# A change to a kernel

A Trainium2 kernel in raw Bass. Each change is traced through the code before it is run; then its result is given, and at the end why.

## The inputs

From the reference program:

~~~python
D_MODEL = 1024
BATCH = 1
SEQ = 256
DEPTH = 1
GRID_W = 64
D_MIX = D_MODEL
D_CONV = D_MIX // 2
D_ATTN = D_MIX - D_CONV
HEAD_DIM = 64
N_HEADS = D_ATTN // HEAD_DIM
CONV_WIDTH = 31
NA_ROWS = 8
NA_COLS = 16
D_FF = -(-8 * D_MODEL // (3 * 256)) * 256
D_IN = 2 * D_CONV + 3 * D_ATTN
EPS = 1e-6
DEPTH_2 = 2
CHUNK = 64
ATTN_WIDTH = D_MODEL // 2
ATTN_HEADS = ATTN_WIDTH // HEAD_DIM
ROPE_DIM = HEAD_DIM // 4
ROPE_THETA = 500000.0
IDX_HEADS = 4
IDX_DIM = 64
IDX_SCALE = (IDX_DIM ** -0.5) * (IDX_HEADS ** -0.5)
TOPK_MAX = 256
QBLOCK = 64
CONV_WIDTH_2 = D_MODEL // 2
CONV_GROUPS = 8
CONV_K = 3
N_BRANCH = 2
MLP_HIDDEN = 4 * D_MODEL
PROJ_SIZES = (ATTN_WIDTH, ATTN_WIDTH, ATTN_WIDTH, IDX_HEADS * IDX_DIM, IDX_DIM, IDX_HEADS,
              CONV_WIDTH_2, CONV_WIDTH_2, CONV_WIDTH_2, N_BRANCH * D_MODEL)
IN_COLS = sum(PROJ_SIZES)
_drawn_inputs = setup_inputs
def setup_inputs(seed=0):
    out = dict(first_inputs(seed))
    for name, value in second_inputs(seed + 1).items():
        if name != "x":
            out[name + "_2"] = value
    return out
def setup_inputs(seed=0):
    import zlib
    import numpy as np
    out = dict(_drawn_inputs(seed))
    spreads = {}
    factors = {'q_norm_g': 5.871,
     'k_norm_g': 7.095,
     'conv_ln_g': 2.86,
     'conv_ln_b': 3.057,
     'norm_final_2': 23.686,
     'rpb': 7.03,
     'norm2_g': 4.217,
     'norm_mix_2': 3.178,
     'norm_mlp_2': 9.408}
    for name, (base, spread) in spreads.items():
        noise = np.random.default_rng([zlib.crc32(name.encode()), seed]).standard_normal(out[name].shape)
        drawn = base * np.exp(spread * noise) if base else spread * noise
        out[name] = __import__('jax').numpy.asarray(drawn.astype(out[name].dtype))
    for name, factor in factors.items():
        out[name] = (out[name] * factor).astype(out[name].dtype)
    return out
~~~

## The kernel

This version passes the check below. Parts that the changes do not touch are left out, as marked.

~~~python
from contextlib import ExitStack, contextmanager
import numpy as np
import concourse.bass as bass
from concourse import mybir
F32 = mybir.dt.float32
F32R = mybir.dt.float32r
ALU = mybir.AluOpType
ACT = mybir.ActivationFunctionType
AX_X = mybir.AxisListType.X
P = 128
D = 1024
T = 256
NT = T // P
KD = D // P
HEADS, DH = 8, 64
DA = HEADS * DH
KA = DA // P
# ... lines 18 to 44 left out
L_CONV, L_ATTN, L_MIX, L_MLP = 22, 26, 30, 34
# ... lines 46 to 48 left out
IDXW = CB0 - IQ0
L_TOKEN_COLS = [IQ0, 0, DA, 2 * DA]
L_COLS = [CC0, CC0 + 256, CH0, CH0 + 256, CB0, CB0 + 256] + [G0 + COLS * i for i in range(8)]
A_COLS = [512, 0, 768, 256]
A_TOKEN_COLS = [1024, 1536, 2048]
A_OUT_ROWS = [2, 3, 0, 1]
# ... lines 55 to 61 stand in the diff
L_FEAT = L_CONV - L_FIRST
POOL_LINKS = 23
SHIFTS = 4
SHIFT_CH = P // SHIFTS
TAP_SETS = (TAPS + SHIFTS - 1) // SHIFTS
SHIFTED = SHIFTS * (TAP_SETS - 1) + T
GROUPS = KA * SHIFTS
# ... lines 69 to 74 left out
class Unit:
# ... lines 76 to 79 left out
    def upto(self, back=0):
        return self.st - back + 1 + RING * self.turns
class Chain:
    def __init__(self, eng, sem):
        self.eng, self.sem, self.n, self.run = eng, sem, 0, 0
    def link(self, ins):
        self.n += 1
        ins.then_inc(self.sem, 1)
        self.eng.wait_ge(self.sem, self.n + self.run)
    def link_apart(self, ins, scratch):
        self.link(ins)
# ... lines 91 to 99 left out
def build(nc, d):
# ... lines 101 to 111 left out
    with ExitStack() as ctx:
        def sb(name, shape, dt=F32):
            return ctx.enter_context(nc.sbuf_tensor(name, shape, dt))
        def sem(name):
            return ctx.enter_context(nc.semaphore(name))
# ... lines 117 to 121 left out
        uhl = sb("uhl", [P, KD, 2 * T], F32R)
        mhi = sb("mhi", [P, KD, T], F32R)
        mlo = sb("mlo", [P, KD, T], F32R)
        big = sb("big", [P, 16, T])
# ... lines 126 to 128 left out
        qT = sb("qT", [P, KA, T])
        kT = sb("kT", [P, KA, T])
        prob = sb("prob", [P, 2, NT * T])
        wk = sb("wk", [P, NT, T])
        cu = sb("cu", [P, KA, T + 2 * PAD + 1])
        y = sb("y", [P, KA, T])
        cB = sb("cB", [P, KA, T])
# ... lines 136 to 152 left out
        rnb = sb("rnb", [P, T])
# ... lines 154 to 162 left out
        uhi, ulo = uhl[:, :, 0:T], uhl[:, :, T:2 * T]
# ... lines 164 to 169 left out
        cC = qtok[:].rearrange("p a (b t) -> p (a b) t", t=T)
        cH = ktok[:].rearrange("p a (b t) -> p (a b) t", t=T)
        lnsq, lne, lnz = cC, cH, cC
# ... lines 173 to 177 left out
        spread = big[:].rearrange("p a b -> p (a b)")[:, HEADS * BIAS_ROW:HEADS * BIAS_ROW + HALF_GROUPS * SHIFTED]
        shifted = spread.rearrange("p (r x) -> p r x", r=HALF_GROUPS)
        mask32 = itmp[:, 0, 0:SHIFT_CH]
        crow = qtok[0:DVE_SETS * SHIFTS * KA, 0, 0:P]
        rq = itmp[:, 2, 0:16]
        kcol = itmp[:, 1, 0:DVE_SETS * SHIFTS * KA]
        kst = [v.rearrange("p a b -> p (a b)").rearrange("p (g r m) -> p g r m", g=TAP_SETS, r=2)
               for v in (cB[:, 0:2, :], cB[:, 2:4, :], wk[:], rtmp[:])]
        mlp_h = [xn[:, 0, :], xn[:, 1, :], xn[:, 2, :]]
        bias_run = big[:].rearrange("p a b -> p (a b)")[:, 0:HEADS * BIAS_ROW].rearrange("p (h x) -> p h x", h=HEADS)
        acc = [ctx.enter_context(nc.psum_tensor(f"acc{i}", [P, 512], F32)) for i in range(4)]
        wide = [ctx.enter_context(nc.psum_tensor(f"wide{i}", [P, 2, 512], F32)) for i in range(2)]
        col = [wide[i // 2][:, i % 2, :] for i in range(4)]
        S_BANK, T_BANK, O_BANK = (acc[0], acc[1]), acc[2], acc[3]
        MU, VAR, CONV_BANK = col[1], col[2], (acc[2], acc[3], col[2], col[0])
        landed = [sem(f"landed{i}") for i in range(RING)]
        w_hi = sem("w_hi")
        w_lo = sem("w_lo")
        used = sem("used")
# ... lines 197 to 210 left out
        acc_ok = sem("acc_ok")
        x_new = sem("x_new")
        sq_done = sem("sq_done")
        sd_done = sem("sd_done")
        u_ps = sem("u_ps")
        u_hi = sem("u_hi")
# ... lines 217 to 222 stand in the diff
        rb_sb = sem("rb_sb")
        glu = sem("glu")
        qsq = sem("qsq")
        qss = sem("qss")
        qsd = sem("qsd")
        qk_tok = sem("qk_tok")
        rope_tok = sem("rope_tok")
        qk_ps = sem("qk_ps")
# ... lines 231 to 267 left out
        merge_rd = sem("merge_rd")
# ... lines 269 to 285 left out
        def unit_size(layer, j):
            if layer and j < 2:
                return KD // 2 * IDXW
            return KA * COLS if layer and L_CONV <= j < L_MIX else UNIT
        def a_unit(j, turns=0):
            return Unit(j, turns)
        def l_unit(l, j, turns=0):
            return Unit(A_UNITS + j, L_UNITS // RING * l + turns)
        def rotate(eng, link, v, nh, tmp):
            x1, x2 = v[:, :, :, 0:ROPE_HALF], v[:, :, :, ROPE_HALF:2 * ROPE_HALF]
            cos = rope[:, :, 0:ROPE_HALF].unsqueeze(2).broadcast_to([P, NT, nh, ROPE_HALF])
            sin = rope[:, :, ROPE_HALF:2 * ROPE_HALF].unsqueeze(2).broadcast_to([P, NT, nh, ROPE_HALF])
            x1c, x2s, x2c, x1s = (tmp[:, r, 0:NT * nh * ROPE_HALF].rearrange("p (t h r) -> p t h r", t=NT, h=nh)
                                  for r in range(4))
            eng.tensor_tensor(x1c, x1, cos, ALU.mult)
            eng.tensor_tensor(x2s, x2, sin, ALU.mult)
            eng.tensor_tensor(x2c, x2, cos, ALU.mult)
            link(eng.tensor_tensor(x1s, x1, sin, ALU.mult))
            eng.tensor_tensor(x1, x1c, x2s, ALU.subtract)
            return eng.tensor_tensor(x2, x2c, x1s, ALU.add)
# ... lines 306 to 309 left out
        def quarter_bank(i, c, layer):
            pair = ((acc[0], col[2]), (acc[2], col[3]), (acc[1], col[0] if layer else acc[0]),
                    (acc[3], col[1] if layer else acc[2]))[i]
# ... lines 313 to 315 left out
        def feature_count(k, f):
            return chunk_count(k, 1 + 2 * (f // 4), f % 4)
        def bias(t, h):
            first = bias_run[:, h, (GRID_ROWS - 2 - 2 * t) * RPB_COLS:(GRID_ROWS - 2 - 2 * t) * RPB_COLS + 1]
            return bass.AP(tensor=first.tensor, offset=first.offset, ap=[first.ap[0], [RPB_COLS, GRID_ROWS], [1, GRID_W]])
        def mid(buf, s):
# ... lines 322 to 327 stand in the diff
            return T if first_block(a) else P * (t + 1)
        block = ctx.enter_context(nc.Block())
        @block.sync
        def _(sp):
            def load(u, src, size=UNIT, free=...):
                free = u if free is ... else free
                if free is not None and not (isinstance(u.turns, int) and u.st < RING):
                    sp.wait_ge(w_lo, free.upto(RING))
                dst = raw[:, u.slot, 0:size].rearrange("p (k n) -> p k n", n=src.shape[-1])
                sp.dma_start(dst, src).then_inc(landed[u.slot], 16)
# ... lines 338 to 342 left out
            sp.dma_start(into[:, 0:KD // 2, :], first[:, 0:KD // 2, :]).then_inc(half_in, 16)
            sp.dma_start(into[:, KD // 2:KD, :], first[:, KD // 2:KD, :]).then_inc(landed[0], 16)
# ... lines 345 to 353 left out
            def taps_of(w, n):
                return bass.AP(tensor=d["params"].tensor, offset=(G_N + w * KA) * P,
                               ap=[[SHIFTS * KA * P, n], [SHIFT_CH, GROUPS], [1, SHIFT_CH]])
            for j in range(1, A_OUT):
# ... lines 358 to 362 left out
                if j == 1:
# ... lines 364 to 366 left out
                    sp.dma_start(crow, d["params"][G_N:G_N + DVE_SETS * SHIFTS * KA, :]).then_inc(taps_in, 16)
# ... lines 368 to 396 left out
            with sp.Fori(0, LAYERS) as l:
                def of(w):
                    return w[:, bass.ds(l, 1)].rearrange("p l k n -> p (l k) n")
                for j in range(L_CONV):
                    h, at = j % 2, (L_TOKEN_COLS[j // 2] if j < L_FIRST else L_COLS[j - L_FIRST])
                    if j < L_FIRST:
                        n = IDXW if j < 2 else DA
                        load(l_unit(l, j), of(w_in2)[:, 4 * h:4 * h + 4, at:at + n], KD // 2 * n,
# ... lines 405 to 407 left out
                for at, w in ((L_CONV, w_conv2), (L_ATTN, w_attn2)):
                    for i in range(4):
                        load(l_unit(l, at + i), of(w)[:, :, COLS * i:COLS * i + COLS], KA * COLS)
# ... lines 411 to 418 left out
            sp.wait_ge(w_lo, A_UNITS + LAYERS * L_UNITS - 2)
# ... lines 420 to 425 left out
        def _(pe):
# ... lines 427 to 430 left out
            def token_half(u, h, banks, n=DA, k=None, between=None):
                wh, wl = (w[:, u.buf, 0:KD // 2 * n].rearrange("p (k n) -> p k n", n=n) for w in (whi, wlo))
                pe.wait_ge(w_hi, u.upto())
                for t in range(NT):
                    for f in range(4):
# ... lines 436 to 438 left out
                        pe.matmul(banks[t][:, 0:n], uhi[:, 4 * h + f, tok], wh[:, f, :], start=h == 0 and f == 0, stop=False)
                        pe.matmul(banks[t][:, 0:n], ulo[:, 4 * h + f, tok], wh[:, f, :], start=False, stop=False)
                    if t == 0 and between:
                        between()
                pe.wait_ge(w_lo, u.upto())
                for t in range(NT):
                    for f in range(4):
                        mm = pe.matmul(banks[t][:, 0:n], uhi[:, 4 * h + f, t * P:t * P + P], wl[:, f, :],
                                       start=False, stop=h == 1 and f == 3)
                mm.then_inc(used, 1)
            def col_features(u, bank, hi_in, lo_in, kc=KD, between=None):
                for c in range(COLS // P):
                    for k in range(kc):
                        cs = slice(c * P, c * P + P)
                        mm = mm3(bank[:, c * T:c * T + T], whi_v(u)[:, k, cs], wlo_v(u)[:, k, cs],
                                 hi_in[:, k, :], lo_in[:, k, :], k == 0, k == kc - 1)
                    if c == 0 and between:
                        between()
                mm.then_inc(used, 1)
            def wide_high(u, n, c, f):
                pe.matmul(col[2 * n + c][:], whi_v(u)[:, f, c * P:c * P + P], uhl[:, f, :], start=f == 0, stop=False)
            def wide_low(u, n):
                pe.wait_ge(w_lo, u.upto())
                for c in range(COLS // P):
                    for f in range(KD):
                        mm = pe.matmul(col[2 * n + c][:, 0:T], wlo_v(u)[:, f, c * P:c * P + P], uhl[:, f, 0:T],
                                       start=False, stop=f == KD - 1)
                mm.then_inc(used, 1)
            def wide_features(u, n, between=None):
                pe.wait_ge(w_hi, u.upto())
                for c in range(COLS // P):
                    for f in range(KD):
                        wide_high(u, n, c, f)
                    if c == 0 and between:
                        between()
                wide_low(u, n)
            def wide_features_after(k, u, n):
                pe.wait_ge(w_hi, u.upto())
# ... lines 477 to 485 left out
            def col_features_after(k, u, bank, ready=None):
# ... lines 487 to 498 left out
                mm.then_inc(used, 1)
# ... lines 500 to 509 left out
            def rows(u, hi_in, lo_in, start, stop):
                rows_half(u, 0, hi_in, lo_in, start, stop)
                rows_half(u, 1, hi_in, lo_in, start, stop).then_inc(used, 1)
# ... lines 513 to 525 left out
            def last_rows(parts, k=None, ready=None, layer=False):
                for i, (t, h) in enumerate(QUARTERS):
                    tok, cs = slice(t * P, t * P + P), slice(h * 512, h * 512 + 512)
                    for n, (u, hi_in, lo_in) in enumerate(parts):
# ... lines 530 to 534 left out
                        if i == 3:
                            mm.then_inc(used, 1)
# ... lines 537 to 550 left out
            def parameter_transposes():
                pe.wait_ge(par_in, 16)
                pe.transpose(col[0][:, 0:G_N], grow[0:G_N, :], ident[0:G_N, 0:G_N]).then_inc(par_ps, 1)
            def tap_transposes():
# ... lines 555 to 557 left out
                pe.transpose(col[2][:, P:P + n], crow, ident[0:n, 0:n]).then_inc(kx_ps, 1)
            def turn(tok, n):
                for b in range(2):
# ... lines 561 to 565 left out
                    tr.then_inc(qk_ps, 1)
# ... lines 567 to 583 left out
            def turn_probs(a, h):
# ... lines 585 to 588 left out
                elif h >= 1:
# ... lines 590 to 614 left out
            def first_half(h):
                if h:
                    pe.wait_ge(w_lo, 1)
# ... lines 618 to 629 left out
            for j in range(A_OUT):
                u = a_unit(j)
                if 0 < j < 4:
                    pe.wait_ge(w_lo, u.upto())
                if j in (4, 6):
                    pe.wait_ge(fevac, j - 2)
                if j == 8:
                    pe.wait_ge(evac, 1)
# ... lines 638 to 641 left out
                if j == 0:
                    col_features_after(0, u, col[0], first_half)
                elif j < 4:
                    col_features(u, col[j % 4], uhi, ulo)
                else:
                    n = j // 2 % 2
                    token_half(u, j % 2, col[2 * n:2 * n + 2], between=first_scores if j == A_OUT - 1 else None)
                if j == 0:
                    tap_transposes()
                if j == 1:
                    spread_rn(col[3], 1)
# ... lines 653 to 663 left out
            for p in range(HEADS // 2):
                if p + 1 < HEADS // 2:
                    score_pair(0, p + 1)
                pe.wait_ge(evac, A_TOKENS - 1 if p == 0 else A_TOKENS)
# ... lines 668 to 674 left out
                elif p == 2:
                    pe.wait_ge(conv_sb, KA)
                    for c in range(KA):
                        mm = pe.matmul(MU[:, 0:T], ones[:], y[:, c, :], start=c == 0, stop=c == KA - 1)
                    mm.then_inc(ln_mu, 1)
                else:
                    pe.wait_ge(ln_sq, 2)
                    for c in range(KA):
                        mm = pe.matmul(VAR[:, 0:T], ones[:], lnsq[:, c, :], start=c == 0, stop=c == KA - 1)
# ... lines 684 to 687 left out
            pe.wait_ge(w_lo, u.upto())
            pe.wait_ge(o_lo, 2)
            rows_half(u, 0, mhi[:, 2 * r:2 * r + 2, :], mlo[:, 2 * r:2 * r + 2, :], True, False)
            value_pair(0, HEADS // 2 - 1)
            rows_half(u, 1, mhi[:, 2 * r:2 * r + 2, :], mlo[:, 2 * r:2 * r + 2, :], True, False,
                      lambda: pe.wait_ge(o_lo, HEADS // 2)).then_inc(used, 1)
            u, r = a_unit(A_OUT + 1), A_OUT_ROWS[1]
            pe.wait_ge(w_lo, u.upto())
            rows(u, mhi[:, 2 * r:2 * r + 2, :], mlo[:, 2 * r:2 * r + 2, :], False, False)
            def conv_rows(i):
                pe.wait_ge(w_lo, a_unit(A_OUT + 2 + i).upto())
                pe.wait_ge(c_lo, i + 1)
            last_rows([(a_unit(A_OUT + 2), mhi[:, 0:2, :], mlo[:, 0:2, :]),
                       (a_unit(A_OUT + 3), mhi[:, 2:4, :], mlo[:, 2:4, :])], 1, conv_rows)
            wide_features_after(1, a_unit(A_FF), 0)
            wide_features(a_unit(A_FF + 1), 1, lambda: spread_rn(acc[3], 2))
            pe.wait_ge(rb_sb, 2)
            def ff_block(q, turns, start):
                gate, up, down = (a_unit(A_FF + 2 + 3 * q + r, turns) for r in range(3))
                pe.wait_ge(ff_g, 2 * turns + q + 1)
                wide_features(gate, 0)
                pe.wait_ge(ff_ok, 2 * turns + q + 1)
                wide_features(up, 1)
                pe.wait_ge(w_lo, down.upto())
                pe.wait_ge(ff_lo, 2 * turns + q + 1)
                rows(down, mid(mhi, q), mid(mlo, q), start, False)
# ... lines 714 to 716 left out
                for q in range(2):
                    ff_block(q, i, False)
            pe.wait_ge(w_lo, a_unit(A_UNITS - 1).upto())
            pe.wait_ge(ff_lo, FF_BLOCKS)
            last_rows([(a_unit(A_UNITS - 1), mid(mhi, 0), mid(mlo, 0))], 2, layer=True)
            for l in range(LAYERS):
# ... lines 723 to 741 stand in the diff
                        pe.wait_ge(idx_tok, 2 * l + 2)
                        for c in range(2):
                            for t in range(NT):
                                pe.transpose(acc[0][:, c * T + t * P:c * T + t * P + P],
                                             iqtok[:, t, c * P:c * P + P], ident[:])
                        for t in range(NT):
# ... lines 748 to 768 left out
                        h = j - 14
                        if h % 2 == 1 and h + 1 < HEADS:
                            score_pair(1 + l, (h + 1) // 2)
                        turn_probs(1 + l, h)
                        if h % 2 == 0 and h >= 2:
                            value_pair(1 + l, h // 2 - 1)
                for i in range(4):
                    u = l_unit(l, L_CONV + i)
                    pe.wait_ge(w_lo, u.upto())
                    pe.wait_ge(fevac, A_FEATURES + L_FEAT * l + min(13 + i, L_FEAT))
                    if i == 0:
                        pe.wait_ge(c_lo, 3 + l)
                    col_features(u, col[i], mhi[:, 0:KA, :], mlo[:, 0:KA, :], KA)
                    if i == 0:
                        value_pair(1 + l, HEADS // 2 - 1)
                for i in range(4):
                    u = l_unit(l, L_ATTN + i)
                    pe.wait_ge(w_lo, u.upto())
                    pe.wait_ge(merge_rd, 8 * l + i + 1)
                    if i == 0:
                        pe.wait_ge(o_lo, HEADS // 2 * (2 + l))
                    col_features(u, col[i], mhi[:, KA:KD, :], mlo[:, KA:KD, :], KA)
                for i in range(4):
                    u = l_unit(l, L_MIX + i)
                    pe.wait_ge(w_lo, u.upto())
                    pe.wait_ge(g_lo, 4 * l + i + 1)
                    if i < 2:
                        rows(u, uhi[:, 2 * i:2 * i + 2, :], ulo[:, 2 * i:2 * i + 2, :], i == 0, False)
                last_rows([(l_unit(l, L_MIX + 2), uhi[:, 4:6, :], ulo[:, 4:6, :]),
                           (l_unit(l, L_MIX + 3), uhi[:, 6:8, :], ulo[:, 6:8, :])], 3 + 2 * l)
                u = l_unit(l, L_MLP)
                wide_features_after(3 + 2 * l, u, 0)
                def block(q, turns, done, start=False):
                    up, down = l_unit(l, L_MLP + 1 + 2 * (q % 3), turns), l_unit(l, L_MLP + 2 + 2 * (q % 3), turns)
                    wide_features(up, (1 + q) % 2)
                    pe.wait_ge(w_lo, down.upto())
                    pe.wait_ge(ff_lo, done + 1)
                    rows(down, mid(mhi, q % 3), mid(mlo, q % 3), start, False)
# ... lines 807 to 812 left out
                pe.wait_ge(w_lo, l_unit(l, L_UNITS - 1).upto())
                pe.wait_ge(ff_lo, FF_BLOCKS + MLP_BLOCKS * l + MLP_BLOCKS)
                last_rows([(l_unit(l, L_UNITS - 1), mid(mhi, 0), mid(mlo, 0))],
                          4 + 2 * l if l + 1 < LAYERS else None, layer=True)
        @block.scalar
        def _(act):
            chain = Chain(act, act_chain)
            def split(u, size=UNIT):
                act.wait_ge(landed[u.slot], u.landed)
                if not (isinstance(u.turns, int) and u.st < SPLIT):
                    act.wait_ge(used, u.upto(SPLIT))
                act.activation(whi[:, u.buf, 0:size], raw[:, u.slot, 0:size], ACT.Copy).then_inc(w_hi, 1)
# ... lines 825 to 829 left out
            def raw_hi(k, gain, at, middle=None, layer=False):
                for i, (t, h) in enumerate(QUARTERS):
                    if i == 2 and middle:
                        middle()
                    for c in range(4):
# ... lines 835 to 837 left out
                        act.activation(uhi[:, f, t * P:t * P + P], quarter_bank(i, c, layer), ACT.Copy,
                                       scale=gain[:, at + f:at + f + 1]).then_inc(u_hi, 1)
            def squares(k):
# ... lines 841 to 845 left out
                for t in range(NT):
                    junk = xnt[:, t, :] if isinstance(k, int) and k == 0 else big[:, 4 * t:4 * t + 4, :].rearrange("p a b -> p (a b)")
# ... lines 848 to 851 left out
            def spread_rn(bank, count):
                act.wait_ge(rb_ps, count)
                act.activation(rnb[:], bank[:, 0:T], ACT.Copy).then_inc(rb_sb, 1)
# ... lines 855 to 859 left out
            def copy_probs(a, h):
# ... lines 861 to 863 left out
                if first_block(a):
                    act.activation(prob[:, h % 2, :], t_bank(a, h)[:], ACT.Copy).then_inc(p_T, 1)
                else:
                    act.activation(prob[:, h % 2, 0:T], T_BANK[:, 0:T], ACT.Copy)
                    act.activation(prob[:, h % 2, T + P:2 * T], T_BANK[:, T + P:2 * T], ACT.Copy).then_inc(p_T, 1)
            def o_split(a, p):
                act.wait_ge(o_ps, HEADS * a + 2 * p + 2)
                act.activation(mhi[:, KA + p, :], O_BANK[:, 0:T], ACT.Copy).then_inc(o_hi, 1)
            def evacuate_tokens(u, n, dst):
                act.wait_ge(used, u.upto())
                for t in range(NT):
                    out = act.activation(dst[:, t, :], col[2 * (n % 2) + t][:], ACT.Copy, scale=rn[:, t:t + 1])
                out.then_inc(evac, 1)
            def copy_turned(a, n, dst, gain=1.0):
                for b in range(2):
                    act.wait_ge(qk_ps, 4 * a + 2 * n + b + 1)
                    act.activation(dst[:, 2 * b:2 * b + 2, :], acc[2 * n + b][:].rearrange("p (c t) -> p c t", c=2),
                                   ACT.Copy, scale=gain).then_inc(qk_T, 1)
            act.dma_start(grow[0:G_N, :], d["params"][0:G_N, :]).then_inc(par_in, 16)
            def parameters():
                act.wait_ge(par_ps, 1)
                act.activation(gcol[:], col[0][:, 0:G_N], ACT.Copy).then_inc(par_sb, 1)
                act.activation(qg[:], col[0][:, G_QG:G_QG + 1], ACT.Copy, scale=SCALE).then_inc(par_sb, 1)
                act.wait_ge(par_sb, 2)
            def split_half(h):
                cs = slice(h * UNIT // 2, h * UNIT // 2 + UNIT // 2)
                act.wait_ge((half_in, landed[0])[h], 16)
                act.activation(whi[:, 0, cs], raw[:, 0, cs], ACT.Copy).then_inc((half_hi, w_hi)[h], 1)
# ... lines 892 to 900 left out
            for j in range(A_OUT):
                u = a_unit(j)
                n = (j - 6) // 2
                if j == 6 or j == 8:
                    act.wait_ge(evac, j // 2 - 2)
# ... lines 906 to 916 left out
                if j == 0:
                    act.wait_ge(kx_ps, 1)
                    act.activation(kx[:], col[2][:, 0:TAP_SETS * GROUPS], ACT.Copy).then_inc(kx_sb, 1)
                    act.activation(kcol, col[2][:, P:P + DVE_SETS * SHIFTS * KA], ACT.Copy).then_inc(kx_sb, 1)
                elif j in (1, 3):
                    if j == 1:
                        spread_rn(col[3], 1)
                    act.wait_ge(fevac, j)
                    act.activation(vtok[:, 0, :], vtok[:, 0, :], ACT.Sigmoid).then_inc(sig, 1)
                elif j in (5, 7, 9):
# ... lines 927 to 949 left out
            for c in range(KA):
# ... lines 951 to 954 left out
            for p in range(2):
                act.wait_ge(c_ok, p + 1)
                act.activation(mhi[:, 2 * p:2 * p + 2, :], y[:, 2 * p:2 * p + 2, :], ACT.Copy).then_inc(c_hi, 1)
# ... lines 958 to 965 left out
            def ff_gate(q, count, gate):
                act.wait_ge(used, gate.upto())
                act.activation(ff_e[q].rearrange("p (c t) -> p c t", c=2), wide[0][:, :, T:2 * T], ACT.Copy).then_inc(ff_b, 1)
                act.wait_ge(ff_g, count)
                act.activation(ff_h[q], ff_e[q], ACT.Sigmoid).then_inc(ff_act, 1)
            def ff_up(q, up):
                act.wait_ge(used, up.upto())
                act.activation(ff_e[1 - q].rearrange("p (c t) -> p c t", c=2), wide[1][:, :, T:2 * T], ACT.Copy).then_inc(ff_c, 1)
            def ff_split(h, s, count):
                act.wait_ge(ff_ok, count)
                act.activation(mid(mhi, s), h.rearrange("p (c t) -> p c t", c=2), ACT.Copy).then_inc(ff_hi, 1)
# ... lines 977 to 989 left out
            with act.Fori(0, LAYERS) as l:
# ... lines 991 to 998 left out
                for j in range(L_CONV):
# ... lines 1000 to 1006 left out
                    if j == 4:
                        act.wait_ge(idx_ps, l + 1)
                        act.activation(iqT, acc[0][:].rearrange("p (c t) -> p c t", c=2), ACT.Copy).then_inc(idx_T, 1)
                        act.activation(ikT, acc[1][:, 0:T], ACT.Copy).then_inc(idx_T, 1)
                    if j == 5:
                        act.wait_ge(lgt_ps, l + 1)
                        for h in range(IDX_HEADS):
                            act.activation(big[:, 2 * h:2 * h + 2, :], acc[h][:].rearrange("p (t k) -> p t k", t=NT),
# ... lines 1015 to 1020 left out
                        o_split(1 + l, (j - 17) // 2)
                    if j == 1:
                        act.wait_ge(used, u.upto())
                        for t in range(NT):
                            act.activation(iqtok[:, t, :], col[2 + t][:, 0:256], ACT.Copy, scale=rn[:, t:t + 1])
                            act.activation(iktok[:, t, 0:64], col[2 + t][:, 256:320], ACT.Copy, scale=rn[:, t:t + 1])
                            out = act.activation(iw[:, t, :], col[2 + t][:, 320:IDXW], ACT.Copy, scale=rni[:, t:t + 1])
# ... lines 1028 to 1033 stand in the diff
                    if j >= 14:
                        copy_probs(1 + l, j - 14)
                for j in range(L_CONV, L_MLP):
                    if j < L_MLP - 1:
                        split(l_unit(l, j + 2), unit_size(True, j + 2))
                    if j == L_CONV:
                        o_split(1 + l, 3)
                        act.wait_ge(fevac, A_FEATURES + L_FEAT * l + L_FEAT)
                    if j < L_MIX:
                        f = 2 * (j - L_CONV) + (KD if j < L_ATTN else -KD)
                        act.activation(big[:, f:f + 2, :], big[:, f:f + 2, :], ACT.Sigmoid).then_inc(gate_ok, 1)
                    if j > L_ATTN and j <= L_MIX:
                        i = j - L_ATTN - 1
                        act.wait_ge(merge_rd, 8 * l + 4 + i + 1)
                        act.activation(uhi[:, 2 * i:2 * i + 2, :], big[:, 2 * i:2 * i + 2, :], ACT.Copy).then_inc(g_hi, 1)
                raw_hi(3 + 2 * l, lg, LG_MLP)
                done = FF_BLOCKS + MLP_BLOCKS * l
                def low_half(s, n, up):
                    act.wait_ge(used, up.upto())
                    act.activation(mlp_h[s].rearrange("p (c t) -> p c t", c=2), wide[n][:, :, T:2 * T], ACT.Copy).then_inc(ff_act, 1)
# ... lines 1054 to 1073 left out
        def _(dve):
            chain = Chain(dve, dve_chain)
            link = chain.link
            def split(u, size=UNIT):
                dve.wait_ge(w_hi, u.upto())
                dve.tensor_tensor(wlo[:, u.buf, 0:size], raw[:, u.slot, 0:size], whi[:, u.buf, 0:size].bitcast(F32),
                                  ALU.subtract).then_inc(w_lo, 1)
            def residual(k, i, unit, scaled):
# ... lines 1082 to 1084 left out
                else:
                    dve.wait_ge(used, unit.upto())
                xq = x[:, t, h * 512:h * 512 + 512]
                if scaled:
                    add = dve.scalar_tensor_tensor(xq, acc[2 * t + h][:], rn[:, t:t + 1], xq, ALU.mult, ALU.add)
                else:
                    add = dve.tensor_tensor(xq, acc[2 * t + h][:], xq, ALU.add)
                add.then_inc(x_new, 1)
            def raw_norm(k, gain, at, unit, scaled, middle=None, layer=False):
                def lo(i):
                    t, h = QUARTERS[i]
                    tok = slice(t * P, t * P + P)
                    for c in range(4):
# ... lines 1098 to 1100 left out
                        dve.scalar_tensor_tensor(ulo[:, f, tok], quarter_bank(i, c, layer),
                                                 gain[:, at + f:at + f + 1], uhi[:, f, tok].bitcast(F32),
                                                 ALU.mult, ALU.subtract).then_inc(u_lo, 1)
# ... lines 1104 to 1116 left out
            def inverse(count):
                dve.wait_ge(sd_done, count)
                link(dve.reciprocal(rn[:, 0:NT], sd[:, 0:NT]))
                for t in range(NT):
                    out = dve.tensor_scalar(diag[:, t, :], ident[:], rn[:, t:t + 1], float(DA), ALU.mult, ALU.mult)
                out.then_inc(diag_ok, 1)
            def softmax_max(a, h):
# ... lines 1124 to 1127 left out
                for t in range(NT):
                    n = keys(a, t)
                    add = bias(t, h) if first_block(a) else wk[:, t, 0:n]
                    ins = dve.tensor_tensor_reduce(expo[h % 4][:, t, 0:n], S_BANK[h % 2][:, t * T:t * T + n], add, 1.0,
                                                   OUTSIDE * 1e6, ALU.add, ALU.max, mx[:, h % 4, t:t + 1])
                    if t == NT - 1:
                        link(ins)
                dve.tensor_scalar(nmx[:, h % 4, :], mx[:, h % 4, :], -1.0, None, ALU.mult).then_inc(s_max, 1)
            def softmax_norm(a, h):
                dve.wait_ge(s_exp, NT * (HEADS * a + h + 1))
                link(dve.reciprocal(rden[:, h % 4, :], den[:, h % 4, :]))
                for t in range(NT):
                    p = expo[h % 4][:, t, 0:keys(a, t)]
                    ins = dve.tensor_scalar(p, p, rden[:, h % 4, t:t + 1], None,
                                            ALU.mult)
                    if t == 0:
                        link(ins)
                ins.then_inc(p_ok, 1)
            def o_split(a, p):
                dve.wait_ge(o_hi, HEADS // 2 * a + p + 1)
                dve.tensor_tensor(mlo[:, KA + p, :], O_BANK[:, 0:T], mhi[:, KA + p, :].bitcast(F32), ALU.subtract)\
                    .then_inc(o_lo, 1)
            def split_half(h):
                cs = slice(h * UNIT // 2, h * UNIT // 2 + UNIT // 2)
                dve.wait_ge((half_hi, w_hi)[h], 1)
                dve.tensor_tensor(wlo[:, 0, cs], raw[:, 0, cs], whi[:, 0, cs].bitcast(F32), ALU.subtract)\
                    .then_inc((half_lo, w_lo)[h], 1)
            def conv_taps():
                n = 0
                for w in range(DVE_SETS * SHIFTS):
                    for c in range(2):
                        if w:
                            dve.wait_ge(conv_dve, n - 1)
                        tap = kcol[:, w * KA + c:w * KA + c + 1]
                        if w == 0:
                            ins = dve.tensor_scalar(y[:, c, :], cu[:, c, 0:T], tap,
                                                    gcol[:, G_DWB + c:G_DWB + c + 1], ALU.mult, ALU.add)
                        else:
                            ins = dve.scalar_tensor_tensor(y[:, c, :], cu[:, c, w:w + T], tap, y[:, c, :],
                                                           ALU.mult, ALU.add)
# ... lines 1168 to 1171 left out
            def scale_gate_a(i):
                dve.wait_ge(used, a_unit(2 * i).upto())
                dve.tensor_tensor(vtok[:, 0, :].rearrange("p (c t) -> p c t", c=2), col[2 * i][:].rearrange("p (c t) -> p c t", c=2),
                                  rnb[:].unsqueeze(1).broadcast_to([P, 2, T]), ALU.mult).then_inc(fevac, 1)
            def gated(i):
                dve.wait_ge(used, a_unit(2 * i + 1).upto())
                dve.wait_ge(sig, i + 1)
                dve.tensor_tensor(vtok[:, 1, :], col[2 * i + 1][:], vtok[:, 0, :], ALU.mult).then_inc(fevac, 1)
                dve.wait_ge(fevac, 2 * i + 2)
                dve.tensor_tensor(cu[:, 2 * i:2 * i + 2, PAD:PAD + T], vtok[:, 1, :].rearrange("p (c t) -> p c t", c=2),
                                  rnb[:].unsqueeze(1).broadcast_to([P, 2, T]), ALU.mult).then_inc(glu, 1)
                dve.wait_ge(glu, i + 1)
            def tap_stationaries(half):
# ... lines 1185 to 1192 left out
                for n, out in enumerate(kst):
# ... lines 1194 to 1196 left out
                    ins = dve.tensor_tensor(out[:, g:TAP_SETS, :, :], kxv[:, g:TAP_SETS, r:r + 2].unsqueeze(3).broadcast_to(shape),
# ... lines 1198 to 1202 left out
            def conv_evac(c):
                dve.wait_ge(conv_ps, c + 1)
                if c < 2:
                    dve.wait_ge(conv_dve, DVE_TAPS)
                    dve.tensor_tensor(y[:, c, :], CONV_BANK[c][:, 0:T], y[:, c, :], ALU.add).then_inc(conv_sb, 1)
                    return
                dve.tensor_scalar(y[:, c, :], CONV_BANK[c][:, 0:T], gcol[:, G_DWB + c:G_DWB + c + 1], None, ALU.add)\
                    .then_inc(conv_sb, 1)
            def norm_probs(h):
                dve.wait_ge(s_exp, NT * (h + 1))
                link(dve.reciprocal(rden[:, h % 4, :], den[:, h % 4, :]))
                for t in range(NT):
                    ins = dve.tensor_scalar(expo[h % 4][:, t, :], expo[h % 4][:, t, :], rden[:, h % 4, t:t + 1], None, ALU.mult)
# ... lines 1216 to 1219 left out
            link(dve.memset(cu[:], 0.0))
# ... lines 1221 to 1226 left out
            for j in range(A_OUT):
# ... lines 1228 to 1235 left out
                if j in (6, 8):
# ... lines 1237 to 1239 left out
                    dve.tensor_reduce(ss[:], xn[:, 0:2, :].rearrange("p t (h d) -> p (t h) d", d=DH), AX_X, ALU.add)\
                        .then_inc(qss, 1)
                    dve.wait_ge(qsd, n + 1)
                    link(dve.reciprocal(rq, sd[:]))
                    dve.tensor_tensor(tok, tok, rq.unsqueeze(2).broadcast_to([P, NT * HEADS, DH]), ALU.mult)\
# ... lines 1245 to 1260 left out
            for p in range(HEADS // 2):
# ... lines 1262 to 1270 left out
                for c in range(2 if p == 2 else 0):
# ... lines 1272 to 1274 left out
                    dve.tensor_tensor(y[:, f, :], y[:, f, :], MU[:, 0:T].unsqueeze(1).broadcast_to([P, 2, T]), ALU.subtract)\
# ... lines 1276 to 1278 left out
            link(dve.reciprocal(lnr, lnsd))
            for c in range(KA):
                dve.tensor_tensor(y[:, c, :], y[:, c, :], lnr, ALU.mult).then_inc(ln_y, 1)
                if c == 0:
                    o_split(0, 3)
            for c in range(KA):
                dve.wait_ge(ln_y, c + 1)
                z = dve.tensor_scalar(lnz[:, c, :], y[:, c, :], gcol[:, G_LNG + c:G_LNG + c + 1],
                                      gcol[:, G_LNB + c:G_LNB + c + 1], ALU.mult, ALU.add)
            link(z)
            for p in range(2):
                f = slice(2 * p, 2 * p + 2)
                dve.wait_ge(ln_e, 2 * p + 2)
                dve.tensor_tensor(y[:, f, :], lnz[:, f, :], lne[:, f, :], ALU.mult).then_inc(c_ok, 1)
            for p in range(2):
                f = slice(2 * p, 2 * p + 2)
                dve.wait_ge(c_hi, p + 1)
                dve.tensor_tensor(mlo[:, f, :], y[:, f, :], mhi[:, f, :].bitcast(F32), ALU.subtract).then_inc(c_lo, 1)
# ... lines 1297 to 1303 left out
            def scale_gate(q, count):
                e = ff_e[q].rearrange("p (c t) -> p c t", c=2)
                dve.wait_ge(ff_b, count)
                link(dve.tensor_tensor(e, wide[0][:, :, 0:T], e, ALU.add))
                dve.tensor_tensor(e, e, rnb[:].unsqueeze(1).broadcast_to([P, 2, T]), ALU.mult).then_inc(ff_g, 1)
            def swiglu(q, count):
# ... lines 1310 to 1312 left out
                dve.tensor_tensor(h, h, e, ALU.mult)
                dve.wait_ge(ff_c, count)
                link(dve.tensor_tensor(v, wide[1][:, :, 0:T], v, ALU.add))
                dve.tensor_tensor(h, h, ff_e[1 - q], ALU.mult).then_inc(ff_ok, 1)
            def ff_split(h, s, count):
                dve.wait_ge(ff_hi, count)
                dve.tensor_tensor(mid(mlo, s), h.rearrange("p (c t) -> p c t", c=2), mid(mhi, s).bitcast(F32),
# ... lines 1320 to 1333 left out
            def select(t, rounds):
                v = wk[:, t, 0:P * (t + 1)]
                for _ in range(rounds):
                    chain.link_apart(dve.max(m8[:], v), apart[:])
                    chain.link_apart(dve.match_replace(v, m8[:], v, TAKEN), apart[:])
            dve.wait_ge(rope_in, 16)
# ... lines 1340 to 1354 stand in the diff
                split(l_unit(l, 2))
                inverse(3 + l)
                dve.tensor_scalar(rni[:], rn[:, 0:NT], IDX_SCALE, None, ALU.mult).then_inc(rn_ok, 1)
# ... lines 1358 to 1368 stand in the diff
                        dve.wait_ge(idx_tok, 2 * l + 1)
                    if j == 2:
                        link(rotate(dve, link, iktok[:, :, 0:64].rearrange("p t (h d) -> p t h d", d=64), 1, itmp))
                        dve.tensor_copy(iktok[:, :, 64:128], iktok[:, :, 0:64]).then_inc(idx_tok, 1)
                    if j == 5:
                        for h in range(IDX_HEADS):
                            dve.wait_ge(lgt_sb, IDX_HEADS * l + h + 1)
                            for t in range(NT):
                                n = P * (t + 1)
                                out, lgt, wt = wk[:, t, 0:n], big[:, 2 * h + t, 0:n], iw[:, t, h:h + 1]
                                if h == 0:
                                    link(dve.tensor_scalar(out, lgt, wt, None, ALU.mult))
                                else:
                                    link(dve.scalar_tensor_tensor(out, lgt, wt, out, ALU.mult, ALU.add))
                        dve.memset(wk[0:CHUNK, 0, CHUNK:P], NOT_ADMISSIBLE)
                        dve.memset(wk[:, 0, P:T], 0.0)
                        link(dve.memset(wk[0:CHUNK, 1, P + CHUNK:T], NOT_ADMISSIBLE))
# ... lines 1386 to 1390 left out
                    if j == 12:
                        dve.tensor_scalar(wk[:], wk[:], -2e38, OUTSIDE, ALU.is_ge, ALU.mult).then_inc(mask_ok, 1)
                        dve.wait_ge(mask_ok, l + 1)
                    if j % 2 == 1 and j >= 17:
                        o_split(1 + l, (j - 17) // 2)
                    if j == 17:
# ... lines 1397 to 1406 stand in the diff
                        f = slice(2 * i, 2 * i + 2)
                        dve.wait_ge(g_hi, 4 * l + i + 1)
                        dve.tensor_tensor(ulo[:, f, :], big[:, f, :], uhi[:, f, :].bitcast(F32), ALU.subtract)\
                            .then_inc(g_lo, 1)
                    if j < L_ATTN:
                        i = j - L_CONV
                        g = big[:, KD + 2 * i:KD + 2 * i + 2, :]
                        dve.wait_ge(gate_ok, 8 * l + i + 1)
                        dve.wait_ge(used, l_unit(l, j).upto())
                        dve.tensor_tensor(g, col[i][:].rearrange("p (c t) -> p c t", c=2), g, ALU.mult).then_inc(merge_rd, 1)
                    elif j < L_MIX:
                        i = j - L_ATTN
                        m = big[:, 2 * i:2 * i + 2, :]
                        dve.wait_ge(gate_ok, 8 * l + 4 + i + 1)
                        dve.wait_ge(used, l_unit(l, j).upto())
                        link(dve.tensor_tensor(m, col[i][:].rearrange("p (c t) -> p c t", c=2), m, ALU.mult))
                        dve.tensor_tensor(m, m, big[:, KD + 2 * i:KD + 2 * i + 2, :], ALU.add).then_inc(merge_rd, 1)
                raw_norm(3 + 2 * l, lg, LG_MLP, l_unit(l, L_MLP - 1), False)
                def square(s, n, count):
                    h = mlp_h[s].rearrange("p (c t) -> p c t", c=2)
                    dve.wait_ge(ff_act, count)
                    link(dve.tensor_tensor(h, wide[n][:, :, 0:T], h, ALU.add))
                    dve.scalar_tensor_tensor(mlp_h[s], mlp_h[s], 0.0, mlp_h[s], ALU.max, ALU.mult).then_inc(ff_ok, 1)
                done = FF_BLOCKS + MLP_BLOCKS * l
                split(l_unit(l, L_MLP + 1))
                dve.wait_ge(sq_done, NT * (3 + 2 * l) + NT)
                link(dve.tensor_scalar(sd[:, 0:NT], ss[:, 0:NT], 1.0 / D, EPS, ALU.mult, ALU.add))
                link(dve.reciprocal(rn[:, 0:NT], sd[:, 0:NT]))
# ... lines 1435 to 1451 left out
            for t in range(NT):
                dve.wait_ge(sd_done, 2 + LAYERS + t + 1)
                link(dve.reciprocal(rn[:, t:t + 1], sd[:, t:t + 1]))
                dve.scalar_tensor_tensor(xnt[:, t, :], x[:, t, :], rn[:, t:t + 1], gfin, ALU.mult, ALU.mult).then_inc(fin, 1)
        @block.gpsimd
        def _(pool):
            chain = Chain(pool, pool_chain)
            link = chain.link
            tmp = [rtmp[:, 0:2, :].rearrange("p a b -> p (a b)"), rtmp[:, 2:4, :].rearrange("p a b -> p (a b)")]
            link(pool.memset(ident[:], 0.0))
            pool.affine_select(out=ident[:], in_=ident[:], compare_op=ALU.not_equal, fill=1.0, base=0,
                               pattern=[[-1, P]], channel_multiplier=1).then_inc(consts, 1)
            link(pool.memset(wmask[:], 0.0))
# ... lines 1465 to 1477 left out
            with chain.loop(LAYERS, POOL_LINKS) as l:
                n0 = A_TOKENS + L_TOKENS * l
                for n, tok in enumerate((qtok, ktok)):
                    pool.wait_ge(evac, n0 + 2 + n)
                    rotate(pool, link, tok[:].rearrange("p t (h d) -> p t h d", d=DH), HEADS, rtmp).then_inc(rope_tok, 1)
                    pool.wait_ge(rope_tok, 2 * l + n + 1)
                pool.wait_ge(lg_ok, l + 1)
                pool.wait_ge(fevac, A_FEATURES + L_FEAT * l + 4)
                link(pool.tensor_tensor(cu[:, :, CONV_K - 1:CONV_K - 1 + T], cC, cH, ALU.mult))
                for w in range(CONV_K):
                    for c in range(KA):
                        tap = lg[:, LG_CONV + w * KA + c:LG_CONV + w * KA + c + 1]
                        out = y[:, c, :] if w == 0 else tmp[c % 2]
                        link(pool.tensor_tensor(out, cu[:, c, w:w + T], tap.broadcast_to([P, T]), ALU.mult))
                        if w:
                            link(pool.tensor_tensor(y[:, c, :], y[:, c, :], out, ALU.add))
                pool.wait_ge(fevac, A_FEATURES + L_FEAT * l + 6)
                pool.tensor_tensor(y[:], y[:], cB[:], ALU.mult).then_inc(c_ok, 1)
# ... lines 1496 to 1525 left out
~~~

## The check

Each version is built for the chip and then run in the instruction-level simulator with its race detector on. The run must end, and the outputs must be finite and agree with the reference within bounds. A version can fail by a data race, a semaphore race, a deadlock, NaN or inf, wrong values, a read of memory that it has not written, or a refusal by the build. The simulator fills memory that was never written with NaN and refuses most reads of bytes that still belong to an earlier tile.

## Change 1, to the kernel above

~~~diff
--- before.py
+++ after.py
@@ -55,7 +55,7 @@
 G_N1, G_N2, G_DWB, G_LNG, G_LNB, G_QG, G_KG, G_LAYER = 0, 8, 16, 20, 24, 28, 29, 30
 LG_MIX, LG_MLP, LG_CONV, LG_N = 0, 8, 16, 28
 G_N = G_LAYER + LAYERS * LG_N
-LAYER_LINKS = 91
+LAYER_LINKS = 105
 L_FIRST = 8
 A_TOKENS, A_FEATURES = 3, 4
 L_TOKENS = L_FIRST // 2
@@ -217,6 +217,7 @@
         u_lo = sem("u_lo")
         evac = sem("evac")
         fevac = sem("fevac")
+        flow = sem("flow")
         rn_ok = sem("rn_ok")
         diag_ok = sem("diag_ok")
         rb_ps = sem("rb_ps")
@@ -322,6 +323,9 @@
             return buf[:, 2 * s:2 * s + 2, :]
         def first_block(a):
             return isinstance(a, int) and a == 0
+        def feature_dst(j):
+            return (cC, cH, cB)[(j - 8) // 2][:, 2 * (j % 2):2 * (j % 2) + 2, :] if j < 14 else \
+                big[:, 2 * (j - 14):2 * (j - 14) + 2, :]
         def t_bank(a, h):
             return (acc[2], col[3])[h % 2] if first_block(a) else T_BANK
         def keys(a, t):
@@ -723,19 +727,17 @@
                 k = 2 + 2 * l
                 for j in range(L_CONV):
                     u = l_unit(l, j)
-                    if j >= L_FIRST:
-                        pe.wait_ge(w_lo, u.upto())
-                    if j in (4, 6, 8, 10):
-                        pe.wait_ge(evac, A_TOKENS + L_TOKENS * l + j // 2 - 1)
-                    if j >= 12:
-                        pe.wait_ge(fevac, A_FEATURES + L_FEAT * l + j - 11)
+                    if j in (4, 6, 8, 9):
+                        pe.wait_ge(evac, A_TOKENS + L_TOKENS * l + (4 if j == 9 else j // 2 - 1))
+                    if j >= 10:
+                        pe.wait_ge(fevac, A_FEATURES + L_FEAT * l + j - 9)
                     if j < 2:
                         token_half(u, j, col[2:4], IDXW, k, None if j else lambda: turn_quarter(k, 3, True))
                     elif j < L_FIRST:
                         n = (j // 2 + 1) % 2
                         token_half(u, j % 2, col[2 * n:2 * n + 2])
                     else:
-                        col_features(u, col[(j + 2) % 4], uhi, ulo)
+                        wide_features(u, (j + 1) % 2)
                     if j == 2:
                         spread_rn(acc[3], 3 + l)
                     if j == 3:
@@ -1028,6 +1030,11 @@
                         out.then_inc(evac, 1)
                     elif j in (3, 5, 7):
                         evacuate_tokens(u, j // 2 + 1, (qtok, ktok, vtok)[j // 2 - 1])
+                    elif j >= L_FIRST:
+                        act.wait_ge(used, u.upto())
+                        if j in (8, 10):
+                            act.wait_ge(qk_ps, 4 * (1 + l) + j - 6)
+                        act.activation(feature_dst(j), wide[(j + 1) % 2][:, :, T:2 * T], ACT.Copy).then_inc(flow, 1)
                     if j == 16:
                         act.wait_ge(c_ok, 3 + l)
                         act.activation(mhi[:, 0:KA, :], y[:], ACT.Copy).then_inc(c_hi, 1)
@@ -1340,15 +1347,12 @@
             with chain.loop(LAYERS, LAYER_LINKS) as l:
                 n0 = A_TOKENS + L_TOKENS * l
                 def feature_evac(j):
-                    dst = (cC, cH, cB)[(j - 8) // 2][:, 2 * (j % 2):2 * (j % 2) + 2, :] if j < 14 else \
-                        big[:, 2 * (j - 14):2 * (j - 14) + 2, :]
-                    dve.wait_ge(used, l_unit(l, j).upto())
+                    dst = feature_dst(j)
                     if j == L_FIRST:
                         dve.wait_ge(rb_sb, 3 + l)
-                    if j in (8, 10):
-                        dve.wait_ge(qk_ps, 4 * (1 + l) + j - 6)
-                    dve.tensor_tensor(dst, col[(j + 2) % 4][:].rearrange("p (c t) -> p c t", c=2),
-                                      rnb[:].unsqueeze(1).broadcast_to([P, 2, T]), ALU.mult).then_inc(fevac, 1)
+                    dve.wait_ge(flow, L_FEAT * l + j - L_FIRST + 1)
+                    link(dve.tensor_tensor(dst, wide[(j + 1) % 2][:, :, 0:T], dst, ALU.add))
+                    dve.tensor_tensor(dst, dst, rnb[:].unsqueeze(1).broadcast_to([P, 2, T]), ALU.mult).then_inc(fevac, 1)
                 dve.tensor_copy(lg[:], gcol[:, bass.ds(l * LG_N + G_LAYER, LG_N)]).then_inc(lg_ok, 1)
                 split(l_unit(l, 0), unit_size(True, 0))
                 raw_norm(2 + 2 * l, lg, LG_MIX, l_unit(l, -1), True, lambda: split(l_unit(l, 1), unit_size(True, 1)), True)
@@ -1358,11 +1362,12 @@
                 for j in range(L_CONV):
                     if j >= 14:
                         softmax_max(1 + l, j - 14)
+                    if j > L_FIRST:
+                        feature_evac(j - 1)
+                    if j >= 14:
                         softmax_norm(1 + l, j - 14)
                     if j:
                         split(l_unit(l, j + 2), unit_size(True, j + 2))
-                    if j > L_FIRST:
-                        feature_evac(j - 1)
                     if j == 1:
                         dve.wait_ge(evac, n0 + 1)
                         rotate(dve, link, iqtok.rearrange("p t (h d) -> p t h d", d=64), IDX_HEADS, itmp).then_inc(idx_tok, 1)
@@ -1397,10 +1402,11 @@
                         dve.wait_ge(c_hi, 3 + l)
                         dve.tensor_tensor(mlo[:, 0:KA, :], y[:], mhi[:, 0:KA, :].bitcast(F32), ALU.subtract).then_inc(c_lo, 1)
                 for j in range(L_CONV, L_MLP):
+                    if j == L_CONV:
+                        feature_evac(L_CONV - 1)
                     if j < L_MLP - 1:
                         split(l_unit(l, j + 2), unit_size(True, j + 2))
                     if j == L_CONV:
-                        feature_evac(L_CONV - 1)
                         o_split(1 + l, 3)
                     if L_ATTN < j <= L_MIX:
                         i = j - L_ATTN - 1
~~~

### Trace

1. The hunks in order.
- `LAYER_LINKS` goes from 91 to 105.
- A semaphore `flow` is added.
- `feature_dst(j)` names the slices of `cC`, `cH`, `cB` and `big`.
- PE: the `w_lo` wait for j >= 8 goes; the waits become evac for j in (4, 6, 8, 9) and fevac `j - 9` for j >= 10; `col_features` into `col[(j + 2) % 4]` becomes `wide_features(u, (j + 1) % 2)`.
- ACT: for j >= 8 it copies `wide[(j + 1) % 2][:, :, T:2 * T]` to the destination and increments `flow`; the `qk_ps` wait moves here.
- DVE `feature_evac`: waits on `flow`, adds the low half into the destination (linked), then multiplies by `rnb`.
- DVE order: `feature_evac(j - 1)` moves between `softmax_max` and `softmax_norm`, ahead of `split`; the last one comes ahead of the first split of the next loop.

2. Link count. `L_FEAT` = 22 - 8 = 14, and each `feature_evac` now makes one `link`. 91 + 14 = 105, which matches the constant.

3. Arithmetic. Does `wide_features` give the same product? `wide_high` multiplies whi by `uhl[:, f, :]`, 512 columns holding uhi and ulo, with start at f == 0. `wide_low` adds wlo by uhi to columns 0:T. So column half 0 holds hi*hi + lo*hi, half 1 holds hi*lo, and the sum is the old three-term product. Chunk c lies in `col[2 * n + c]`, which is `wide[n][:, c, :]`, so the destination order [P, 2, T] agrees. One matmul writes 512 fp32, one whole bank. `used` still rises once per unit.

4. Removed `w_lo` wait. `wide_features` opens with `pe.wait_ge(w_hi, u.upto())`, and `wide_low` waits `w_lo` before reading wlo. Both weight reads are covered.

5. Bank reuse at the start. Tokens: j = 4, 5 use `n = (j // 2 + 1) % 2` = 1, so col[2:4]; j = 6, 7 use n = 0, so col[0:2]. Feature 8 uses `wide[1]` = col[2], col[3]; it waits evac +3, which is the evacuation issued at j = 5. Feature 9 uses `wide[0]` and waits evac +4, from j = 7. Both are covered.

6. Middle and end of the feature loop. Feature 10 uses `wide[1]` again and waits fevac +1, feature 8. Feature 16 waits +7, feature 14. Feature 21 waits +12, feature 19, and uses `wide[(21 + 1) % 2]` = `wide[0]`, that is col[0] and col[1]. Feature 20 is in `wide[1]`. Within the loop each pair is freed before its reuse, and since ACT's read precedes `flow` and DVE's wait, the fevac increment covers ACT's read too.

7. ACT's new writes. The `qk_ps` wait came along: at j = 8 and 10 ACT waits until `qtok` and `ktok` have been transposed before overwriting them as cC and cH. For `big` from j = 14: DVE reads the logits at j == 5, then issues split 14 at j = 12, PE needs that `w_lo`, and ACT waits for `used` of unit 14. For cB in a later layer, ACT waited `c_ok` at j == 16 of the layer before, after Pool's product had read cB. These hold.

8. DVE's new pair. The first op adds a PSUM tensor and an SBUF tensor: one PSUM input, legal. The write to `dst` is linked before the second op reads it, which the Trainium skill's VectorE page requires, since the drain does not make a same-engine read after a write safe. `rnb` is still guarded at j == 8 by `rb_sb`.

9. Deadlock question. DVE at step j waits `flow` of feature j - 1; ACT issues that at its step j - 1 once PE finishes the unit. PE unit j - 1 needs feature j - 3, evacuated at DVE step j - 2, and a split issued at step j - 3. No cycle appears in the printed lines.

10. What follows the loop on PE? The unchanged code is `for i in range(4)` with
`pe.wait_ge(fevac, A_FEATURES + L_FEAT * l + min(13 + i, L_FEAT))` and `col_features(u, col[i], mhi[:, 0:KA, :], ...)`.
For i = 0 the wait is +13. Feature j is increment j - 7, so 13 means feature 20; feature 21 is the fourteenth. In the old code feature 21 sat in col[3] and col[0] held feature 18, so +13 was ample. Now col[0] holds chunk 0 of feature 21.

11. Does another wait on PE cover feature 21 before col[0] is written at i = 0?
- `pe.wait_ge(w_lo, u.upto())` for unit 22: DVE issues split 22 at j = 20 (`l_unit(l, j + 2)`), before even `feature_evac(20)`.
- `c_lo` >= 3 + l: issued around j = 16 or 17.
- PE's own `turn_probs(1 + l, 7)` after unit 21: its inner waits are only partly printed, but the normalised probabilities of head 7 come from `softmax_norm` at DVE j = 21, ahead of `feature_evac(L_CONV - 1)`, which runs at j == L_CONV. ACT's copy of head 7 also follows its feature-21 copy, but it consumes this very transpose, so PE cannot be waiting for it.

None of the printed waits reaches the fourteenth fevac or the fourteenth `flow`.

12. Consequence. PE can issue the start matmul of unit 22 into col[0] while ACT reads `wide[0][:, :, T:2 * T]` or DVE reads `wide[0][:, :, 0:T]` for feature 21. Unit 22 writes columns 0:T with c = 0 and T:2T with c = 1, so both readers' bytes are hit. The Trainium skill's PSUM page says that TensorE and another engine on one bank and quadrant at once is a collision, with no arbitration. For i = 1 the wait is `min(14, 14)` = 14, so col[1] is safe; only i = 0 is exposed.

13. Wrong gate values for one chunk could also follow if PE is early, but the unordered accesses come first. The place is reached in the first layer, l = 0, and the ordering is missing on every schedule. The forecast is a data race on PSUM bank col[0], between the matmul of unit L_CONV and the evacuation of feature 21.

Verdict before the run: it fails with a data race (chance of passing: 6 in 100).

### Result

The version failed with a data race.

~~~text
PsumBankConflict: PSUM bank conflict (core 0): Activation READ(wide0) and the earlier PE WRITE(wide0) both use PSUM bank 4, partitions 0-31, and nothing orders them: the earlier instruction is PE instruction #2394 and engine Activation is only synchronized with PE instructions through #2382.
Prior Instruction I-2705 :  PE Matmult out=[dt.float32@wide0_set:[[1024, 128], [1, 256]]] in=[dt.float32r@mhi_set+512:[[2048, 128], [1, 256]], dt.float32r@wlo_set+512:[[6144, 128], [1, 128]]] start_tensor_calc=False stop_tensor_calc=False tile_size=(128, 128) tile_position=(0, 0) 
Current Instruction I-6219 : ACT Activation wait:S[used]>=R[Activation_tmp_6216] out=[dt.float32@big_set+3584:[[4096, 128], [1, 512]]] in=[dt.float32@wide0_set+256:[[1024, 128], [512, 2], [1, 256]], 0, 1, 0] func=ActivationFunctionType.Copy  update:S[flow]++1
~~~

## Trying a fix

Steps 10 to 12 found it: `wide0` at offset 256 going to `big_set+3584` is feature 21, and PE instruction #2394, reading `mhi_set`, is unit `L_CONV` in col[0]. For i = 0 the PE wait must demand `L_FEAT`, not 13.

~~~diff
--- before.py
+++ after.py
@@ -778,5 +778,5 @@
                     u = l_unit(l, L_CONV + i)
                     pe.wait_ge(w_lo, u.upto())
-                    pe.wait_ge(fevac, A_FEATURES + L_FEAT * l + min(13 + i, L_FEAT))
+                    pe.wait_ge(fevac, A_FEATURES + L_FEAT * l + L_FEAT)
                     if i == 0:
                         pe.wait_ge(c_lo, 3 + l)
~~~

The fourteenth `fevac` follows DVE's read of `wide[0]`, and through `flow` ACT's read, so both precede the matmul into col[0]. Deadlock looks unlikely: `feature_evac(L_CONV - 1)` now stands before the split and `o_split` of DVE's next loop, and ACT's copy precedes its wait for head 7's transpose. No count changes. The remaining risk is a second ordering fault in later layers or left-out lines, which the first stop would have hidden. Chance of passing: 87 in 100.

The patched version passed the check.

The run confirms that a wait for all fourteen features clears the conflict; the patched version was not run on a chip. The patch cures the fault. At i = 0 it gives up the overlap of unit `L_CONV`'s matmuls with feature 21's evacuation; for i of 1 to 3 the count was 14 already. "must demand `L_FEAT`" holds as long as that unit writes col[0] or col[1], the two banks of feature 21. That ACT's copy precedes its transpose wait rests partly on left-out lines.

## Why change 1 failed

A wait that frees a bank has to count the last reader of what lies there now. The old 13 was safe because col[0] then held feature 18, the eleventh increment, two short of the thirteenth.

A chip would be exposed to harm: by the Trainium skill's PSUM page, a TensorE write at the same time as a ScalarE read in one bank and quadrant raises an error and mostly spoils the read. Not run.

The trace in hindsight. The trace's forecast was right. Steps 10 to 12 decided it and hold. Recounted: 91 + 14 = 105; feature 16 waits for 7, feature 14; feature 21 waits for 12, feature 19; at i = 1 the wait is 14.

Step 11 leaned partly on left-out lines inside `turn_probs`; the message settles that doubt, since nothing there orders ACT's read with the matmul. Step 12 named ACT's or DVE's read; the reported pair is ACT's. The wrong gate values of step 13 share this cause, and the patched version's wait removes it; no run shows them.

To carry over. When a change moves results to other PSUM banks, recount the waits of the next unchanged code that reuses those banks: which increment frees each bank now, set against the number that code waits for.
